# A change to a kernel

A Trainium2 kernel in Tile. Each change is traced through the code before it is run; then its result is given, and at the end why.

## The reference

~~~python
import math
import jax, jax.numpy as jnp
from jax import lax
import numpy as np
D_MODEL = 1024
BATCH = 1
SEQ = 512
DEPTH = 2
N_MIXERS = 2
N_POOL_LAYERS = (DEPTH + 1) // 2
N_ATTN_LAYERS = DEPTH // 2
ALPHA = (2.0 * DEPTH) ** 0.25
BETA = (8.0 * DEPTH) ** -0.25
LN_EPS = 1e-5
POOL_WINDOWS = (2, 4, 8, 16)
N_GROUPS = len(POOL_WINDOWS)
GROUP_W = D_MODEL // N_GROUPS
HEAD_DIM = 64
N_HEADS = D_MODEL // (2 * HEAD_DIM)
V_DIM = 2 * HEAD_DIM
D_ATTN = N_HEADS * V_DIM
Q_BLOCK = 128
NUM_BUCKETS = 32
MAX_EXACT = NUM_BUCKETS // 2
MAX_DISTANCE = 128
D_FF = ((int(math.ceil(8 * D_MODEL / 3)) + 255) // 256) * 256
kernel_name = "hybrid_pool_diffattn_deepnorm"
def _layernorm(x, g, b):
    xf = x.astype(jnp.float32)
    mu = jnp.mean(xf, axis=-1, keepdims=True)
    var = jnp.mean(jnp.square(xf - mu), axis=-1, keepdims=True)
    y = (xf - mu) * lax.rsqrt(var + LN_EPS)
    return (y * g.astype(jnp.float32) + b.astype(jnp.float32)).astype(x.dtype)
def _multiscale_pool(x, w, scale):
    B, S, D = x.shape
    xg = x.astype(jnp.float32).reshape(B, S, N_GROUPS, GROUP_W)
    cs = jnp.pad(jnp.cumsum(xg, axis=1), ((0, 0), (1, 0), (0, 0), (0, 0)))
    t = jnp.arange(S)
    pooled = []
    for g, win in enumerate(POOL_WINDOWS):
        hi = cs[:, 1:, g]
        lo = jnp.pad(cs[:, :S + 1 - win, g], ((0, 0), (win - 1, 0), (0, 0)))
        cnt = jnp.minimum(t + 1, win).astype(jnp.float32)[None, :, None]
        pooled.append((hi - lo) / cnt)
    pooled = jnp.stack(pooled, axis=2)
    mixed = jnp.einsum('bsgc,gcd->bsgd', pooled - xg, w.astype(jnp.float32))
    return (mixed.reshape(B, S, D) * scale.astype(jnp.float32)).astype(x.dtype)
def _rel_bucket(rel):
    n = jnp.maximum(rel, 0)
    is_small = n < MAX_EXACT
    nf = jnp.maximum(n, 1).astype(jnp.float32)
    large = MAX_EXACT + (jnp.log(nf / MAX_EXACT) / math.log(MAX_DISTANCE / MAX_EXACT)
                         * (NUM_BUCKETS - MAX_EXACT)).astype(jnp.int32)
    large = jnp.minimum(large, NUM_BUCKETS - 1)
    return jnp.where(is_small, n, large)
def _diff_attention(x, w_qkv, w_o, lam_p, subln_g, rel_table, lambda_init):
    B, S, D = x.shape
    qkv = x @ w_qkv
    q, k, v = jnp.split(qkv, 3, axis=-1)
    q = q.reshape(B, S, N_HEADS, 2, HEAD_DIM).transpose(0, 2, 3, 1, 4)
    k = k.reshape(B, S, N_HEADS, 2, HEAD_DIM).transpose(0, 2, 3, 1, 4)
    v = v.reshape(B, S, N_HEADS, V_DIM).transpose(0, 2, 1, 3)
    lp = lam_p.astype(jnp.float32)
    lam = (jnp.exp(jnp.sum(lp[0] * lp[1])) - jnp.exp(jnp.sum(lp[2] * lp[3])) + lambda_init)
    sm_scale = HEAD_DIM ** -0.5
    outs = []
    for qb in range(S // Q_BLOCK):
        q0 = qb * Q_BLOCK
        kend = q0 + Q_BLOCK
        s = jnp.einsum('bhcqd,bhckd->bhcqk', q[:, :, :, q0:kend], k[:, :, :, :kend]).astype(jnp.float32) * sm_scale
        rel = (q0 + jnp.arange(Q_BLOCK))[:, None] - jnp.arange(kend)[None, :]
        bias = rel_table[_rel_bucket(rel)].astype(jnp.float32).transpose(2, 0, 1)
        s = jnp.where(rel >= 0, s + bias[None, :, None], -jnp.inf)
        p = jax.nn.softmax(s, axis=-1)
        a = p[:, :, 0] - lam * p[:, :, 1]
        outs.append(jnp.einsum('bhqk,bhkv->bhqv', a.astype(v.dtype), v[:, :, :kend]))
    o = jnp.concatenate(outs, axis=2).astype(jnp.float32)
    o = o * lax.rsqrt(jnp.mean(jnp.square(o), axis=-1, keepdims=True) + LN_EPS)
    o = o * subln_g.astype(jnp.float32) * (1.0 - lambda_init)
    o = o.transpose(0, 2, 1, 3).reshape(B, S, D_ATTN).astype(x.dtype)
    return o @ w_o
def _swiglu(x, w_gate, w_up, w_down):
    return (jax.nn.silu(x @ w_gate) * (x @ w_up)) @ w_down
def setup_inputs(seed: int = 0) -> dict:
    key = jax.random.key(seed)
    ks = jax.random.split(key, 20)
    f32 = jnp.float32
    nrm = lambda k, s: jax.random.normal(k, s, f32)
    x = nrm(ks[0], (BATCH, SEQ, D_MODEL))
    pool_w = nrm(ks[1], (N_POOL_LAYERS, N_GROUPS, GROUP_W, GROUP_W)) * (GROUP_W ** -0.5) * BETA
    pool_scale = 1.0 + 0.02 * nrm(ks[2], (N_POOL_LAYERS, D_MODEL))
    w_qk = nrm(ks[3], (N_ATTN_LAYERS, D_MODEL, 2 * D_ATTN)) * (D_MODEL ** -0.5)
    w_v = nrm(ks[4], (N_ATTN_LAYERS, D_MODEL, D_ATTN)) * (D_MODEL ** -0.5) * BETA
    w_qkv = jnp.concatenate([w_qk, w_v], axis=-1)
    w_o = nrm(ks[5], (N_ATTN_LAYERS, D_ATTN, D_MODEL)) * (D_ATTN ** -0.5) * BETA
    lam_p = 0.1 * nrm(ks[6], (N_ATTN_LAYERS, 4, HEAD_DIM))
    subln_g = 1.0 + 0.02 * nrm(ks[7], (N_ATTN_LAYERS, V_DIM))
    rel_table = 0.5 * nrm(ks[8], (NUM_BUCKETS, N_HEADS))
    w_gate = nrm(ks[9], (DEPTH, D_MODEL, D_FF)) * (D_MODEL ** -0.5) * BETA
    w_up = nrm(ks[10], (DEPTH, D_MODEL, D_FF)) * (D_MODEL ** -0.5) * BETA
    w_down = nrm(ks[11], (DEPTH, D_FF, D_MODEL)) * (D_FF ** -0.5) * BETA
    ln_mix_g = 1.0 + 0.02 * nrm(ks[12], (DEPTH, D_MODEL))
    ln_mix_b = 0.02 * nrm(ks[13], (DEPTH, D_MODEL))
    ln_ffn_g = 1.0 + 0.02 * nrm(ks[14], (DEPTH, D_MODEL))
    ln_ffn_b = 0.02 * nrm(ks[15], (DEPTH, D_MODEL))
    return {"x": x, "pool_w": pool_w, "pool_scale": pool_scale, "w_qkv": w_qkv, "w_o": w_o,
            "lam_p": lam_p, "subln_g": subln_g, "rel_table": rel_table, "w_gate": w_gate,
            "w_up": w_up, "w_down": w_down, "ln_mix_g": ln_mix_g, "ln_mix_b": ln_mix_b,
            "ln_ffn_g": ln_ffn_g, "ln_ffn_b": ln_ffn_b}
def reference(x, pool_w, pool_scale, w_qkv, w_o, lam_p, subln_g, rel_table, w_gate,
              w_up, w_down, ln_mix_g, ln_mix_b, ln_ffn_g, ln_ffn_b):
    for i in range(DEPTH):
        j = i // N_MIXERS
        if i % N_MIXERS == 0:
            h = _multiscale_pool(x, pool_w[j], pool_scale[j])
        else:
            lambda_init = 0.8 - 0.6 * math.exp(-0.3 * i)
            h = _diff_attention(x, w_qkv[j], w_o[j], lam_p[j], subln_g[j], rel_table, lambda_init)
        x = _layernorm(ALPHA * x + h, ln_mix_g[i], ln_mix_b[i])
        x = _layernorm(ALPHA * x + _swiglu(x, w_gate[i], w_up[i], w_down[i]), ln_ffn_g[i], ln_ffn_b[i])
    return x
_drawn_inputs = setup_inputs
def setup_inputs(seed=0):
    import zlib
    import numpy as np
    out = dict(_drawn_inputs(seed))
    spreads = {}
    factors = {'pool_scale': 8.0, 'subln_g': 8.0}
    for name, (base, spread) in spreads.items():
        noise = np.random.default_rng([zlib.crc32(name.encode()), seed]).standard_normal(out[name].shape)
        drawn = base * np.exp(spread * noise) if base else spread * noise
        out[name] = __import__('jax').numpy.asarray(drawn.astype(out[name].dtype))
    for name, factor in factors.items():
        out[name] = (out[name] * factor).astype(out[name].dtype)
    return out
~~~

## The kernel

This version passes the check below. Parts that the changes do not touch are left out, as marked.

~~~python
import math
from contextlib import ExitStack
import ml_dtypes
import numpy as np
import concourse.bass as bass
import concourse.tile as tile
from concourse import mybir
from concourse._compat import with_exitstack
from concourse.masks import make_identity
F32 = mybir.dt.float32
F32R = mybir.dt.float32r
BF16 = mybir.dt.bfloat16
AF = mybir.ActivationFunctionType
ALU = mybir.AluOpType
P = 128
S = 512
D = 1024
FF = 2816
DEPTH = 2
KB = D // P
SB = S // P
FB = FF // P
HEADS = 8
HD = 64
WINDOWS = (2, 4, 8, 16)
GW = D // 4
ALPHA = (2.0 * DEPTH) ** 0.25
EPS = 1e-5
LAMBDA_INIT = 0.8 - 0.6 * math.exp(-0.3 * 1)
NUM_BUCKETS = 32
MAX_EXACT = 16
MAX_DISTANCE = 128
MASKED = -1.0e30
LINE = 640
NEAR = 512
BAND = 144
OFF = [0, 128, 384, 768]
AOFF = [896, 256, 640, 0]
AW = 1408
NSC = 1280
WBUFS = 6
RAWS = 5
HALF = FB // 2
DOWN = ("P1", "Q5", "P6", "Q3", "P7", "P2", "Q4")
SPLIT = (3, 4, 5, 6, 7, 8, 9, 10)
EARLY = (1, 0)
PRE = SPLIT[:2]
SUMS = 1
NO_SUMS = (3, 3, 10)
SPARED = {2: 6}
ORDER = "f0 f1 f2 f3 p3 f4 p4 f5 p5 p6 p7 p8 p9 p10".split()
def units(layer):
    todo = [(u[0], int(u[1:])) for u in ORDER]
    return [u for u in todo if u[0] == "p" or u[1] >= EARLY[layer]]
def lookahead(k, p):
    return 4 if k in PRE else 6
AFFINE = {("P6", 2): (0, 1), ("P6", 3): (1, 1), ("Q3", 1): (2, 0), ("Q3", 2): (3, 0)}
GATE = ("P1", "Q5", "P6", "Q3", "P7", "P2", "Q4")
BEGUN = ("P6", "Q5", "P7", "Q3", "Q4")
PAIRS = [(0, 2), (2, 2), (4, 2), (6, 2), (8, 2), (10, 1)]
@with_exitstack
def trunk(ctx, tc, x, wall, pscale, lam_p, subln, table, lng, lnb, band, first, onehot, out):
    nc = tc.nc
    keep = ctx.enter_context(tc.tile_pool(name="keep", bufs=1))
    ps = ctx.enter_context(tc.tile_pool(name="ps", bufs=8, space=bass.MemoryType.PSUM))
    dram = ctx.enter_context(tc.tile_pool(name="dram", bufs=1, space=bass.MemoryType.DRAM))
    def bank(name):
        return ps.tile([P, 512], F32, tag="bank", name=name)
    xt = keep.tile([P, 2, 2, KB, 256], F32R, name="xt")
    def region(name):
        return keep.tile([P, 8192], F32R, tag="region", name=name)
    pooled = region("pooled").rearrange("p (i k t) -> p i k t", i=2, k=KB)
    ph, pl = pooled[:, 0], pooled[:, 1]
    def weight_pair(name):
        return tuple(
            keep.tile([P, 1024], F32R, tag=f"w{q}", name=f"{name}{q}", bufs=WBUFS) for q in "hl"
        )
    first_pair = weight_pair("pw0")
    res = keep.tile([P, SB, D], F32, name="res")
    def load_x(s):
        for d in range(2):
            c = slice(d * 512, (d + 1) * 512)
            nc.sync.dma_start(out=res[:, s, c], in_=x[s * P : (s + 1) * P, c])
    parts = {}
    raws = {}
    fetched = [0]
    divided = [0]
    attn = 2 + 3 * FB
    vrow = {c: attn + 2 * c for c in range(4)}
    qrow = attn + 8
    def rows_of_ffn(layer, c):
        g = list(range(c, c + 2 * EARLY[layer]))
        g += [c + 4 * k + i for k in PRE for i in (0, 3)]
        for kind, i in units(layer):
            g += [c + 2 * i + j for j in range(2)] if kind == "f" else [c + 4 * i + j for j in range(4)]
        return g + list(range(c + 2 * FB, c + 3 * FB))
    order_of_rows = (
        [vrow[0], vrow[0] + 1, vrow[3], vrow[3] + 1, qrow, qrow + 1, vrow[0], vrow[0] + 1]
        + [qrow + 2, qrow + 3, vrow[2], vrow[2] + 1]
        + list(range(qrow + 4, qrow + 2 * HEADS))
    )
    rows_of_wall = [0, 1] + rows_of_ffn(0, 2)
    attn = len(rows_of_wall)
    rows_of_wall += order_of_rows + list(range(qrow + 2 * HEADS, qrow + 3 * HEADS))
    rows_of_wall += rows_of_ffn(1, qrow + 3 * HEADS)
    total = len(rows_of_wall)
    added = {attn + 6 + r: vrow[1] + r for r in range(2)}
    by_dma = {attn + c for c in (9, *range(12, 24))}
    def fetch(upto):
        while fetched[0] < min(upto, total):
            c = fetched[0]
            raws[c] = keep.tile([P, 1024], F32, tag="raw", name=f"raw{c}", bufs=RAWS)
            nc.sync.dma_start(out=raws[c], in_=wall[rows_of_wall[c]])
            if c in added:
                nc.gpsimd.dma_start(out=raws[c], in_=wall[added[c]], accum_op=ALU.add)
            fetched[0] += 1
    def split(dst_h, dst_l, src, scale=1.0, low=None):
        if scale != 1.0:
            nc.scalar.mul(dst_h, src, scale)
            nc.vector.scalar_tensor_tensor(
                dst_l, src, scale, dst_h.bitcast(F32), op0=ALU.mult, op1=ALU.subtract
            )
        else:
            nc.scalar.copy(dst_h, src)
            (low or nc.vector).tensor_tensor(dst_l, src, dst_h.bitcast(F32), op=ALU.subtract)
    def ready(upto, low=None):
        while divided[0] < min(upto, total):
            c = divided[0]
            fetch(c + RAWS)
            h, l = weight_pair(f"w{c}")
            raw = raws.pop(c)
            if c in by_dma:
                nc.scalar.copy(h, raw)
                nc.scalar.mul(l, raw, -1.0)
                nc.gpsimd.dma_start(
                    out=l, in_=wall[rows_of_wall[c]].bitcast(F32R), accum_op=ALU.add
                )
            else:
                split(h, l, raw, low=low)
            parts[c] = (h, l)
            divided[0] += 1
    def weights(c):
        ready(c + 1)
        return parts[c]
    def mm3(acc, a, b, start, stop):
        (ah, al), (bh, bl) = a, b
        nc.tensor.matmul(acc, ah, bh, start=start, stop=False)
        nc.tensor.matmul(acc, ah, bl, start=False, stop=False)
        nc.tensor.matmul(acc, al, bh, start=False, stop=stop)
    ident = keep.tile([P, P], F32, name="ident")
    make_identity(nc, ident)
    mhalf = keep.tile([P, 1], F32, name="mhalf")
    nc.gpsimd.memset(mhalf, -0.5)
    eps_t = keep.tile([P, 1], F32, name="eps_t")
    nc.gpsimd.memset(eps_t, EPS)
    gT = keep.tile([P, 2 * DEPTH, KB], F32, name="gT")
    bT = keep.tile([P, 2 * DEPTH, KB], F32, name="bT")
    def x_at(k, lo, hi):
        if hi - lo > 256:
            return tuple(xt[:, :, i, k, :] for i in range(2))
        a = lo // 256
        return tuple(xt[:, a, i, k, lo - 256 * a : hi - 256 * a] for i in range(2))
    def wide(acc, lo, hi):
        return acc.rearrange("p (a b) -> p a b", a=2) if hi - lo > 256 else acc[:, lo:hi]
    gbs = {}
    def load_gb(n):
        gb = keep.tile([P, 2, D], F32, tag="gb", name=f"gb{n}")
        nc.sync.dma_start(out=gb[:, 0, :], in_=lng[n : n + 1, :].broadcast_to([P, D]))
        nc.sync.dma_start(out=gb[:, 1, :], in_=lnb[n : n + 1, :].broadcast_to([P, D]))
        gbs[n] = gb
    def residual(s, d, acc, scale=ALPHA):
        z = res[:, s, d * 512 : (d + 1) * 512]
        nc.vector.scalar_tensor_tensor(z, z, scale, acc, op0=ALU.mult, op1=ALU.add)
    stats = {}
    def stat(n, s, d):
        if (n, s) not in stats:
            stats[n, s] = keep.tile([P, 2, 6], F32, tag="st", name=f"st{n}_{s}", bufs=4)
        nc.vector.bn_stats(stats[n, s][:, d, :], res[:, s, d * 512 : (d + 1) * 512])
    scales = {}
    def spread_of(n, s):
        mv = keep.tile([P, 2], F32, tag="mv", name=f"mv{n}_{s}", bufs=2)
        nc.vector.bn_aggr(mv, stats.pop((n, s)))
        rs = keep.tile([P, 1], F32, tag="rs", name=f"rs{n}_{s}", bufs=2)
        nc.vector.tensor_scalar(rs, mv[:, 1:2], scalar1=EPS, scalar2=None, op0=ALU.add)
        nc.gpsimd.tensor_tensor(rs, rs, mhalf, op=ALU.pow)
        scales[n, s] = (mv, rs)
    def norm(n, s, done=None):
        if (n, s) not in scales:
            spread_of(n, s)
        mv, rs = scales.pop((n, s))
        z = res[:, s, :]
        if not done:
            nc.vector.tensor_scalar(
                z, z, scalar1=mv[:, 0:1], scalar2=rs, op0=ALU.subtract, op1=ALU.mult
            )
            return
        gb = gbs[n]
        halves = [slice(d * 512, (d + 1) * 512) for d in range(2)]
        for c in halves:
            nc.vector.scalar_tensor_tensor(
                z[:, c], z[:, c], mv[:, 0:1], gb[:, 0, c], op0=ALU.subtract, op1=ALU.mult
            )
        for c in halves:
            nc.vector.scalar_tensor_tensor(
                z[:, c], z[:, c], rs, gb[:, 1, c], op0=ALU.mult, op1=ALU.add
            )
            done(s, c)
    def affine(n, s, d=None):
        c = slice(0, D) if d is None else slice(d * 512, (d + 1) * 512)
        z = res[:, s, c]
        gb = gbs[n]
        nc.vector.tensor_tensor(z, z, gb[:, 0, c], op=ALU.mult)
        nc.vector.tensor_tensor(z, z, gb[:, 1, c], op=ALU.add)
    turns = {}
    def transposed(n, s):
        turns[n, s] = [bank(f"pt{n}_{s}_{i}") for i in range(2)]
        for kk in range(KB):
            nc.tensor.transpose(
                turns[n, s][kk // 4][:, kk % 4 * P : (kk % 4 + 1) * P],
                res[:, s, kk * P : (kk + 1) * P],
                ident,
            )
    def turned(n, s, kept=None):
        for i, pt in enumerate(turns.pop((n, s))):
            if kept:
                y = kept[i][:, :, s % 2 * P : (s % 2 + 1) * P]
            else:
                y = keep.tile([P, 4, P], F32, tag="y", name=f"y{n}_{s}_{i}", bufs=2)
            for k in range(4):
                kk = 4 * i + k
                nc.scalar.activation(
                    y[:, k, :],
                    pt[:, k * P : (k + 1) * P],
                    AF.Identity,
                    bias=bT[:, n, kk : kk + 1],
                    scale=gT[:, n, kk : kk + 1],
                )
            o = (s % 2) * P
            split(*(xt[:, s // 2, j, 4 * i : 4 * i + 4, o : o + P] for j in range(2)), y)
    def turned_apart(n, s):
        o = (s % 2) * P
        pts = turns.pop((n, s))
        ys = [
            keep.tile([P, 4, P], F32, tag="y", name=f"y{n}_{s}_{i}", bufs=2) for i in range(2)
        ]
        hs, ls = (
            [xt[:, s // 2, j, 4 * i : 4 * i + 4, o : o + P] for i in range(2)] for j in range(2)
        )
        def affine_of(i, k):
            kk = 4 * i + k
            return pts[i][:, k * P : (k + 1) * P], bT[:, n, kk : kk + 1], gT[:, n, kk : kk + 1]
        def in_full(i):
            for k in range(4):
                a, bias, scale = affine_of(i, k)
                nc.vector.tensor_scalar(
                    ys[i][:, k, :], a, scalar1=scale, scalar2=bias, op0=ALU.mult, op1=ALU.add
                )
# ... lines 258 to 265 left out
    def turn(n, s, kept=None):
        transposed(n, s)
        turned(n, s, kept)
    flip, flipped = transposed, turned
    def two_rows(c):
        return wall[vrow[c] : vrow[c] + 2].rearrange("r p t -> p r t")
    talls = []
    def tall_step(step):
        if step == 0:
            talls.append(keep.tile([P, 2, D], F32, tag="gb", name="tall"))
            nc.sync.dma_start(out=talls[0], in_=two_rows(0))
        else:
            nc.gpsimd.dma_start(out=talls[0], in_=two_rows(step), accum_op=ALU.add)
    lines = dram.tile([HEADS, LINE], F32, name="lines")
    ctx.enter_context(tc.manual_schedule())
    with tc.tile_pool(name="pool", bufs=1) as pp:
        bnd = pp.tile([P, 4, BAND], BF16, name="bnd")
        nc.scalar.dma_start(out=bnd, in_=band)
        load_x(0)
        d0 = pp.tile([16, 4, 16], F32, name="d0")
        nc.scalar.dma_start(out=d0, in_=first)
        scrow = pp.tile([1, D], F32, name="scrow")
# ... lines 288 to 294 left out
        tb = pp.tile([33, HEADS], F32, name="tb")
        nc.gpsimd.memset(tb, MASKED)
        nc.sync.dma_start(out=tb[:32, :], in_=table)
        oh_ = pp.tile([33, NEAR], F32, name="oh_")
# ... lines 299 to 301 left out
        fh = pp.tile([P, 4, 256], F32R, name="fh")
        bh = pp.tile([P, 4, 512], F32R, name="bh")
        fl = pp.tile([P, 4, 256], F32R, name="fl")
# ... lines 305 to 311 left out
        )
        def split_x(s, d, low=None):
            c = slice(d * 512, (d + 1) * 512)
            split(xnh[:, s, c], xnl[:, s, c], res[:, s, c], low=low)
        one = pp.tile([1, P], F32R, name="one")
        nc.gpsimd.memset(one.bitcast(F32), 1.0)
        sch = pp.tile([1, D], F32R, name="sch")
        scl = pp.tile([1, D], F32R, name="scl")
# ... lines 320 to 332 left out
        def scale_weights(c):
            raw = raws[c]
            for j in range(2):
                r = raw[:, j * 512 : (j + 1) * 512].rearrange("p (k e) -> p k e", k=2)
                nc.vector.tensor_tensor(
                    r,
                    r,
                    scb[c][:, j * GW : (j + 1) * GW].unsqueeze(1).to_broadcast([P, 2, GW]),
                    op=ALU.mult,
                )
        def pool_weights(c):
            h, l = weight_pair(f"pw{c}") if c else first_pair
            split(h, l, raws.pop(c))
            pw.append((h, l))
            divided[0] += 1
        mm = nc.tensor.matmul
        def xk(t, s, k):
            return t[:, s, k * P : (k + 1) * P]
        made = {(0, g): bank(f"pool0_{g}") for g in range(4)}
        def spread():
            for c in range(2):
                scb.append(bank(f"sc{c}"))
                cc = slice(c * 512, (c + 1) * 512)
                mm(scb[c], one, sch[:, cc], start=True, stop=False)
                mm(scb[c], one, scl[:, cc], start=False, stop=True)
        def low(t, ks):
            parts = ((xnh, fh), (xnh, fl), (xnl, fh)) if t == 0 else ((xnh, bh), (xnl, bh))
            for d in range(2):
                for e, (a, b) in enumerate(parts):
                    for k in ks[4 * d : 4 * d + 4]:
                        g = k // 2
                        mm(
                            made[0, g][:, (k % 2) * 256 : (k % 2 + 1) * 256],
                            xk(a, t, k), b[:, g, 0:256], start=t == e == k % 2 == 0,
                            stop=t == 1 and e == 1 and k % 2 == 1, skip_group_check=True,
                        )
        def high(blocks, ks):
            for s in blocks:
                c = (3 - s) * P
                for k in ks:
                    g = k // 2
                    o = made[1, g][:, (k % 2) * 256 : (k % 2 + 1) * 256]
                    b = bh[:, g, c : c + 256]
                    mm(o, xk(xnh, s, k), b, start=s == 1 and k % 2 == 0, stop=False)
                    mm(o, xk(xnl, s, k), b, start=False, stop=s == 3 and k % 2 == 1)
        def split_pooled(half, *groups):
            for g in groups:
                c = slice(half * 256, (half + 1) * 256)
                split(
                    ph[:, 2 * g : 2 * g + 2, c],
                    pl[:, 2 * g : 2 * g + 2, c],
                    made[half, g].rearrange("p (k t) -> p k t", k=2),
                )
        mixes = {}
        def mixed(s, *ds):
            if s not in mixes:
                mixes[s] = [bank(f"mix{s}_{d}") for d in range(2)]
            acc = mixes[s]
            for g in [2 * d + i for d in ds for i in range(2)]:
                h, l = pw[g // 2]
                o = acc[g // 2][:, (g % 2) * GW : (g % 2 + 1) * GW]
                for k in range(2):
                    kk = 2 * g + k
                    c0 = (g % 2) * 512 + k * GW
                    mm3(
                        o,
                        (ph[:, kk, s * P : (s + 1) * P], pl[:, kk, s * P : (s + 1) * P]),
                        (h[:, c0 : c0 + GW], l[:, c0 : c0 + GW]),
                        k == 0,
                        k == 1,
                    )
        def summed(s, *ds):
            for d in ds:
                residual(s, d, mixes[s][d])
                stat(0, s, d)
        split_x(2, 0, nc.gpsimd)
        split_x(2, 1, nc.gpsimd)
        low(0, range(8))
        spread()
        low(1, range(8))
        for g in range(4):
            made[1, g] = bank(f"pool1_{g}")
        scale_weights(0)
        split_pooled(0, 0, 1)
        high((1, 2), range(4))
        scale_weights(1)
        pool_weights(0)
        split_pooled(0, 2, 3)
        high((1, 2), range(4, 8))
        split_x(3, 0, nc.gpsimd)
        split_x(3, 1)
        pool_weights(1)
        mixed(0, 0)
        high((3,), range(8))
        mixed(0, 1)
        mixed(1, 0, 1)
        ready(3, nc.gpsimd)
        summed(0, 0)
        split_pooled(1, 0, 1)
        mixed(2, 0)
        summed(0, 1)
        spread_of(0, 0)
        split_pooled(1, 2, 3)
        norm(0, 0)
        tbh = pp.tile([33, HEADS], F32R, name="tbh")
        tbl = pp.tile([33, HEADS], F32R, name="tbl")
        ohr = pp.tile([33, NEAR], F32R, name="ohr")
        line = pp.tile([HEADS, LINE], F32, name="line")
        far = pp.tile([HEADS, 1], F32, name="far")
        nc.gpsimd.memset(line[:, NEAR:], 0.0)
        split(tbh, tbl, tb)
        nc.scalar.copy(ohr, oh_)
        transposed(0, 0)
        mixed(2, 1)
        mixed(3, 0)
        lines_bank = bank("lines")
        mm(lines_bank[:HEADS], tbh, ohr, start=True, stop=False)
        mm(lines_bank[:HEADS], tbl, ohr, start=False, stop=True)
        summed(1, 0, 1)
        spread_of(0, 1)
        residual(2, 0, mixes[2][0])
        norm(0, 1)
        transposed(0, 1)
        mixed(3, 1)
        turned(0, 0)
        turned_apart(0, 1)
        ready(4)
        stat(0, 2, 0)
        summed(2, 1)
        spread_of(0, 2)
        ready(5)
        norm(0, 2)
        ready(6)
        summed(3, 0, 1)
        spread_of(0, 3)
        ready(7)
        norm(0, 3)
        nc.scalar.copy(far, lines_bank[:HEADS, NEAR - 1 :])
        nc.scalar.activation(
            line[:, :NEAR], lines_bank[:HEADS], AF.Identity, bias=far, scale=-1.0
        )
        nc.scalar.dma_start(out=lines, in_=line)
        load_gb(0)
    base = [2]
    ROWS = [slice(k, k + n) for k, n in PAIRS]
    def ffn(layer, late):
        n = 2 * layer + 1
        final = n == 2 * DEPTH - 1
        c0 = base[0]
        c1 = c0 + 2 * FB + 2 * len(PRE)
        down = min(rows_of_wall[c0:c1]) + 2 * FB
        early = EARLY[layer]
        tt = nc.vector.tensor_tensor
        with tc.tile_pool(name=f"ffn{layer}", bufs=1) as fp:
            hid = fp.tile([P, FB, S], F32, name=f"hid{layer}")
            xs = region(f"xs{layer}").rearrange("p (m i k t) -> p m i k t", m=4, i=2, k=4)
            order = [k + j * HALF for k in range(HALF) for j in range(2)]
            tsum = dram.tile([4, len(PAIRS), P, 1024], F32, name=f"tsum{layer}")
            ssum = dram.tile([P, 2, 2, HALF, 256], F32, name=f"ssum{layer}")
            def block(i, b):
                if PAIRS[i][1] == 2:
                    return wall[down + 4 * i + b]
                return wall[down + 20 + b // 2][:, (b % 2) * 512 : (b % 2 + 1) * 512]
            items = [(p, i) for p in DOWN for i in range(len(PAIRS))]
            made, drops, prepared = {}, {}, [0, 0]
            fetched_items = [0]
            held = [fetched[0] - divided[0]]
            def fetch_item(j):
                p, i = items[j]
                w = 512 * PAIRS[i][1]
                t = keep.tile([P, 1024], F32, tag="raw", name=f"r{layer}_{j}", bufs=RAWS)[:, :w]
                src = {"P1": 0, "P2": 2, "Q3": 3}
                if p in src:
                    nc.sync.dma_start(out=t, in_=block(i, src[p]))
                else:
                    m = {"Q5": 0, "P6": 3, "P7": 1, "Q4": 2}[p]
                    nc.sync.dma_start(out=t, in_=tsum[m, i, :, :w])
                drops[j] = t
            def refill():
                while held[0] < RAWS:
                    if fetched[0] < c1:
                        fetch(fetched[0] + 1)
                    elif fetched_items[0] < len(items):
                        fetch_item(fetched_items[0])
                        fetched_items[0] += 1
                    else:
                        return
                    held[0] += 1
            chunks, number, steps = [], {}, []
            def step(kind, j):
                if kind == "cast" and steps and steps[-1][0] == "low":
                    steps.insert(len(steps) - 1, (kind, j))
                else:
                    steps.append((kind, j))
            def plain_chunk(key, c):
                number[key] = len(chunks)
                chunks.append((c, ()))
                step("cast", number[key])
                step("low", number[key])
            row = [c0]
            def rows(count):
                row[0] += count
                return range(row[0] - count, row[0])
            def plain_chunks(f):
                for i, c in enumerate(rows(2)):
                    plain_chunk((f, i), c)
            def pair_chunks(k):
                c = rows(4)
                todo = [(c[0], ()), (c[0], (c[0], c[1])), (c[0], (c[0], c[2])), (c[2], ())]
                todo += [(c[1], (c[1], c[2])), (c[3], ()), (c[0], (c[0], c[3]))]
                begun = k in PRE
                for p in BEGUN if begun else GATE:
                    m = GATE.index(p)
                    number[k, m, "pair"] = len(chunks)
                    chunks.append(todo[m])
                if not begun:
                    step("cast", number[k, 0, "pair"])
                order_of = (
                    "sum 1, cast 1, sum 4, cast 3, cast 4, low 1, sum 2, cast 2, low 2, low 4, "
                    "low 3, sum 6, cast 6, low 6"
                    if begun else
                    "low 0, sum 1, cast 1, sum 4, cast 3, cast 4, low 1, sum 2, cast 2, low 3, "
                    "low 2, sum 6, cast 5, cast 6, low 4, low 5, low 6"
                )
                for w in order_of.split(", "):
                    steps.append((w[:-2], number[k, int(w[-1]), "pair"]))
            for f in range(early):
                plain_chunks(f)
            for k in PRE:
                for m, c in zip((0, 5), rows(2)):
                    plain_chunk((k, m, "pair"), c)
            for kind, i in units(layer):
                (plain_chunks if kind == "f" else pair_chunks)(i)
            uses = {}
            for kind, j in steps:
                c, pair = chunks[j]
                for d in pair if kind == "sum" else (c,):
                    uses[d] = (kind, j)
            halves = {j: parts[c0 + j] for j in range(divided[0] - c0)}
            finished = set(halves)
            while steps and steps[0][1] in finished:
                steps.pop(0)
            steps = [w for w in steps if w[1] not in finished]
            def advance(upto, strict=False):
                upto = min(upto, len(chunks))
                while not all(j in finished for j in range(upto)):
                    kind, j = steps.pop(1 if strict and steps[0][1] >= upto else 0)
                    c, pair = chunks[j]
                    refill()
                    t = raws[c]
                    if kind == "sum":
                        tt(t, raws[pair[0]], raws[pair[1]], op=ALU.add)
                    elif kind == "cast":
                        halves[j] = weight_pair(f"g{layer}_{j}")
                        nc.scalar.copy(halves[j][0], t)
                    else:
                        h, l = halves[j]
                        tt(l, t, h.bitcast(F32), op=ALU.subtract)
                        finished.add(j)
                    for d in set((c,) + pair):
                        if uses[d] == (kind, j):
                            raws.pop(d)
                            held[0] -= 1
            def ahead(upto):
                advance(upto)
                if upto > len(chunks):
                    prepare(upto - len(chunks), upto - len(chunks))
            def product(acc, j, lo, hi, apart=None):
                h, l = halves[j]
                if apart:
                    for i, (w, e, ks) in enumerate(apart):
                        for k in ks:
                            nc.tensor.matmul(
                                wide(acc, lo, hi), (h, l)[w][:, k * P : (k + 1) * P],
                                x_at(k, lo, hi)[e], start=i == 0 and k == ks[0],
                                stop=i == len(apart) - 1 and k == ks[-1],
                            )
                    return
                for k in range(KB):
                    mm3(
                        wide(acc, lo, hi),
                        (h[:, k * P : (k + 1) * P], l[:, k * P : (k + 1) * P]),
                        x_at(k, lo, hi),
                        k == 0,
                        k == KB - 1,
                    )
            def gated(f, pg, pu):
                sg = keep.tile([P, S], F32, tag="y", name=f"sg{layer}_{f}", bufs=2)
                nc.scalar.activation(sg, pg, AF.Silu)
                tt(hid[:, f, :], sg, pu, op=ALU.mult)
            def quarter(a, i, b):
                return xt[:, a, i, 4 * b : 4 * b + 4, :]
            def spare(row):
                return hid[:, row : row + 2, :].rearrange("p r (a t) -> p (r a) t", a=2)
            second_half = spare(3), spare(14)
            def sums_of_x():
                r0, r1 = second_half
                r2, r3 = spare(5), spare(16)
                def whole(t, a, b):
                    tt(t, quarter(a, 0, b).bitcast(F32), quarter(a, 1, b).bitcast(F32), op=ALU.add)
                def high(m, t):
                    nc.scalar.copy(xs[:, m, 0], t)
                def low(m, t):
                    tt(xs[:, m, 1], t, xs[:, m, 0].bitcast(F32), op=ALU.subtract)
                whole(r2, 0, 0)
                yield
                whole(r3, 0, 1)
                yield
                tt(r1, r0, r1, op=ALU.subtract)
                high(0, r1)
                tt(r0, r2, r0, op=ALU.subtract)
                high(2, r0)
                yield
                tt(r2, r1, r2, op=ALU.subtract)
                high(1, r2)
                low(0, r1)
                yield
                tt(r3, r3, r2, op=ALU.add)
                high(3, r3)
                low(1, r2)
                yield
                low(2, r0)
                yield
                low(3, r3)
                yield
            terms = {}
            rows_of = hid.rearrange("p (j k) t -> p j k t", j=2)
            def term_slice(k):
                return slice(k % 2 * 512, (k % 2 + 1) * 512)
            def load_terms(k):
                if k < HALF - 1:
                    c = down + 4 * (k // 2)
                    src = wall[c : c + 4][:, :, term_slice(k)].rearrange("(j r) p t -> p j r t", j=2)
                else:
                    src = wall[down + 20 : down + 22].rearrange("j p (r t) -> p j r t", r=2)
                if k == 1:
                    t = rows_of[:, :, 7:9, :]
                elif k % 2 == 0 and k < HALF - 1:
                    t = rows_of[:, :, 9:11, :]
                else:
                    t = keep.tile([P, 2, 2, 512], F32, tag="gb", name=f"b{layer}_{k}")
                for j in range(2):
                    nc.gpsimd.dma_start(out=t[:, j], in_=src[:, j])
                nc.gpsimd.dma_start(out=t[:, 0], in_=src[:, :, 1], accum_op=ALU.add)
                terms[k] = t
            def sum_terms(k):
                t = terms.pop(k)
                tt(t[:, 1, 1], t[:, 0, 0], t[:, 1, 1], op=ALU.add)
                tt(t[:, 1, 0], t[:, 1, 1], t[:, 1, 0], op=ALU.add)
                yield
                dst = tsum[:, k // 2, :, term_slice(k)].rearrange("(j r) p t -> p j r t", j=2)
                for j in range(2):
                    nc.scalar.dma_start(out=dst[:, j], in_=t[:, j])
                if k + 2 < HALF - 1 and k != 1:
                    load_terms(k + 2)
                if k == HALF - 2:
                    load_terms(HALF - 1)
            summed_rows = [0]
            behind = []
            def weight_sums():
                g = sum_terms(summed_rows[0])
                summed_rows[0] += 1
                next(g)
                behind.append(g)
            def sum_hidden(k):
                first, second = hid[:, k, :256], hid[:, k, 256:]
                a12, a22 = hid[:, k + HALF, :256], hid[:, k + HALF, 256:]
                u = fp.tile([P, 2, 256], F32, tag="u", name=f"u{layer}_{k}", bufs=1)
                v = fp.tile([P, 2, 2, 256], F32R, tag="v", name=f"v{layer}_{k}", bufs=2)
                tt(u[:, 0, :], first, second, op=ALU.subtract)
                tt(second, second, a22, op=ALU.subtract)
                tt(u[:, 1, :], a12, first, op=ALU.subtract)
                tt(u[:, 1, :], u[:, 1, :], second, op=ALU.add)
                yield
                nc.scalar.copy(v[:, :, 0, :], u)
                yield
                tt(v[:, :, 1, :], u, v[:, :, 0, :].bitcast(F32), op=ALU.subtract)
                yield
                nc.scalar.dma_start(out=ssum[:, :, :, k, :], in_=v.bitcast(F32))
            def catch_up():
                for g in list(behind):
                    if next(g, g) is g:
                        behind.remove(g)
            def split_item(j):
                w = 512 * PAIRS[items[j][1]][1]
                h, l = (t[:, :w] for t in weight_pair(f"d{layer}_{j}"))
                split(h, l, drops.pop(j))
                made[j] = (h, l)
            def left(j):
                p, i = items[j]
                r, m = ROWS[i], PAIRS[i][1]
                o = 2 * (j % 2)
                t = xs[:, j // 2 % 4, :, o : o + m, :]
                if p in ("P7", "Q3"):
                    nc.gpsimd.dma_start(out=t.bitcast(F32), in_=ssum[:, 0 if p == "P7" else 1, :, r, :])
                else:
                    q = slice(r.start + HALF, r.stop + HALF)
                    src = {
                        "P1": hid[:, r, :256], "Q5": hid[:, r, 256:], "P6": hid[:, r, :256],
                        "P2": hid[:, q, :256], "Q4": hid[:, q, 256:],
                    }[p]
                    if p == "P6":
                        tt(src, hid[:, r, 256:], src, op=ALU.subtract)
                    split(t[:, 0], t[:, 1], src)
                made[j] += (t[:, 0], t[:, 1])
            def prepare(upto, lefts):
                while prepared[0] < min(upto, len(items)):
                    refill()
                    split_item(prepared[0])
                    held[0] -= 1
                    prepared[0] += 1
                while prepared[1] < min(lefts, len(items)):
                    left(prepared[1])
                    prepared[1] += 1
            accs = [(bank(f"g{layer}_{f}"), bank(f"u{layer}_{f}")) for f in range(early)]
            load_terms(0)
            load_terms(1)
            sums = sums_of_x()
            def both(t):
                return t.rearrange("p (f t) -> p f t", f=2)
            def half_product(acc, j, left, start, stop, high_first=False):
                h, l = halves[j]
                xh, xl = left
                terms_of = ((h, xh), (h, xl), (l, xh))
                places = [(f, kk) for f in range(2) for kk in range(4)]
# ... lines 758 to 784 left out
            def turn_late():
                if products[0] in late:
                    turn(n - 1, late[products[0]], second_half)
                products[0] += 1
# ... lines 789 to 824 left out
            def plain(f):
# ... lines 826 to 835 left out
                if f < SB:
                    affine(n - 1, f, f // 2)
                if f not in NO_SUMS:
                    weight_sums()
                if f == 3:
# ... lines 841 to 843 left out
            def strassen(k):
# ... lines 845 to 850 left out
                def tile_of(i):
                    return keep.tile([P, S], F32, tag="y", name=f"sg{layer}_{k}_{i}", bufs=2)
                for p in BEGUN if begun else GATE:
# ... lines 854 to 883 left out
                    elif p == "Q4":
                        tt(first, both(g0), first, op=ALU.mult)
                        tt(second, both(g1), second, op=ALU.mult)
                if k not in NO_SUMS[1:]:
                    weight_sums()
                if k not in SPARED:
# ... lines 890 to 895 left out
            def store(s, c):
                nc.sync.dma_start(out=out[s * P : (s + 1) * P, c], in_=res[:, s, c])
            def add_to(s, d, acc, scale=1.0, op=ALU.add):
                z = res[:, s, d * 512 : (d + 1) * 512]
                nc.vector.scalar_tensor_tensor(z, z, scale, acc, op0=ALU.mult, op1=op)
# ... lines 901 to 988 left out
    def attention():
        n = 2
        with tc.tile_pool(name="attn", bufs=1) as ap:
            lp = ap.tile([P, 4, HD], F32, tag="bias", name="lp", bufs=2)
# ... lines 993 to 996 left out
            gcol = ap.tile([P, 1], F32, name="gcol")
            nc.sync.dma_start(out=gcol, in_=subln.rearrange("o p -> p o"))
            ones = ap.tile([P, P], F32R, name="ones")
            nc.gpsimd.memset(ones.bitcast(F32), 1.0)
            nlam = ap.tile([P, 1], F32, name="nlam")
            vals = ap.tile([P, SB, D], F32, name="vals")
# ... lines 1003 to 1006 left out
            def quarter_tile(tag, name):
                if tag[0] == "p":
                    t = ap.tile([P, NSC], F32, tag=tag, name=name)
                else:
                    t = ap.tile([P, AW], F32R, tag=tag, name=name).bitcast(F32)
                return t[:, :1024].rearrange("p (k t) -> p k t", k=4)
            r0, r1, r2, r3 = (quarter_tile(t, f"r{t}") for t in ("p0", "p1", "ah", "al"))
            def scalars():
                lj = ap.tile([P, HD], F32, name="lj")
                le = ap.tile([P, 2], F32, name="le")
# ... lines 1017 to 1041 left out
            def take(count):
                c = where[0]
                where[0] += count
                return [weights(c + i) for i in range(count)]
# ... lines 1046 to 1061 left out
            def part(half, side, s):
                return vals[:, 2 * half + s, side * 512 : (side + 1) * 512]
            def split_values(h):
                vh = ap.tile([P, SB, P], F32R, tag="vh", name=f"vh{h}")
                vl = ap.tile([P, SB, P], F32R, tag="vl", name=f"vl{h}")
                split(vh, vl, vals[:, :, h * P : (h + 1) * P])
                vs[h] = (vh, vl)
            def query(acc, w):
                wh, wl = w
                for k in range(KB):
                    mm3(
                        wide(acc, 0, S),
                        (wh[:, k * P : (k + 1) * P], wl[:, k * P : (k + 1) * P]),
                        x_at(k, 0, S),
                        k == 0,
                        k == KB - 1,
                    )
            def split_query(h, nm, acc):
                if h == 0:
                    tags = (("sqh", F32R), ("sql", F32R)) if nm == "q" else (("sq", F32), ("rso", F32))
                    hh, ll = (ap.tile([P, S], d, tag=t, name=f"{nm}{t}") for t, d in tags)
                    if nm == "k":
                        hh, ll = hh.bitcast(F32R), ll.bitcast(F32R)
                else:
                    hh, ll = (slots[6 if nm == "q" else 7][:, i, :] for i in range(2))
                split(hh, ll, acc, -(HD**-0.5) if nm == "q" else 1.0)
                qk[h, nm] = (hh, ll)
            def load_bias(h):
                t = ap.tile([P, S], F32, tag="bias", name=f"bias{h}", bufs=2)
                row = lines[h : h + 1, :]
                nc.sync.dma_start(
                    out=t,
                    in_=bass.AP(
                        tensor=row.tensor,
                        offset=row.offset + 1,
                        ap=[[1, P], [1, S]],
                    ),
                )
                biases[h] = t
            def start_scores(h):
                soft[h] = [ap.tile([P, NSC], F32, tag=f"p{c}", name=f"p{c}_{h}") for c in range(2)]
                mn = ap.tile([P, 4, 2], F32, tag="mn", name=f"mn{h}", bufs=2)
                sm = ap.tile([P, 4, 2], F32, tag="sm", name=f"sm{h}", bufs=2)
                w1 = ap.tile([P, 4], F32, tag="w1", name=f"w1_{h}", bufs=2)
                mid[h] = (mn, sm, w1)
# ... lines 1107 to 1140 left out
            def combine(h, q):
                _, sm, w1 = mid[h]
                p0, p1 = soft[h]
                r = slice(OFF[q], OFF[q] + (q + 1) * P)
                nc.vector.reciprocal(sm[:, q, :], sm[:, q, :])
                nc.vector.tensor_scalar(
                    p1[:, r], p1[:, r], scalar1=sm[:, q, 1:2], scalar2=nlam,
                    op0=ALU.mult, op1=ALU.mult,
                )
                nc.vector.scalar_tensor_tensor(
                    p0[:, r], p0[:, r], sm[:, q, 0:1], p1[:, r], op0=ALU.mult, op1=ALU.add
                )
# ... lines 1153 to 1167 left out
            def mix(h):
# ... lines 1169 to 1179 left out
                sq = ap.tile([P, S], F32, tag="sq", name=f"sq{h}")
                sh = ap.tile([P, S], F32R, tag="sqh", name=f"sqh{h}")
                sl = ap.tile([P, S], F32R, tag="sql", name=f"sql{h}")
                nc.scalar.activation(sq, acc, AF.Square)
                split(sh, sl, sq, low=nc.gpsimd if h < HEADS - 1 else None)
                outs[h] = (acc, sh, sl)
            def root(h):
                acc, sh, sl = outs[h]
                ss = bank(f"ss{h}")
                nc.tensor.matmul(ss, ones, sh, start=True, stop=False)
                nc.tensor.matmul(ss, ones, sl, start=False, stop=True)
                rs = ap.tile([P, S], F32, tag="rso", name=f"rso{h}")
                nc.scalar.activation(rs, ss, AF.Ln, bias=eps_t, scale=1.0 / (2 * HD))
                nc.scalar.activation(rs, rs, AF.Exp, scale=-0.5)
                outs[h] = (acc, rs)
            def scaled(h):
                acc, rs = outs[h]
                nc.vector.scalar_tensor_tensor(rs, acc, gcol, rs, op0=ALU.mult, op1=ALU.mult)
                oh, ol = (slots[h if h < 6 else 16 + h][:, i, :] for i in range(2))
                split(oh, ol, rs)
                outs[h] = (oh, ol)
# ... lines 1201 to 1215 left out
            def whole_x(t, a, b):
                nc.vector.tensor_tensor(
                    t, xt[:, a, 0, 4 * b : 4 * b + 4].bitcast(F32),
                    xt[:, a, 1, 4 * b : 4 * b + 4].bitcast(F32), op=ALU.add,
                )
            def high(m, t):
                nc.scalar.copy(sums[:, m, 0], t)
            def low(m, t):
                nc.vector.tensor_tensor(
                    sums[:, m, 1], t, sums[:, m, 0].bitcast(F32), op=ALU.subtract
                )
            def combined(t, a, b, op):
                nc.vector.tensor_tensor(t, a, b, op=op)
            def pair_of(name, raw):
                h, l = weight_pair(name)
                split(h, l, raw)
                return h, l
# ... lines 1233 to 1257 left out
            for s in range(2):
                nc.scalar.copy(part(0, 0, s), vb[s])
            low(3, r0)
            low(0, r2)
            wide6 = [pair_of(f"vt{r}", tall[:, r]) for r in range(2)]
            nc.gpsimd.dma_start(out=tall, in_=two_rows(3), accum_op=ALU.add)
# ... lines 1264 to 1276 left out
            for r in range(2):
                values("P7", r, va, wide7[r])
            low(1, r1)
            wide4 = [pair_of(f"vu{r}", tall[:, r]) for r in range(2)]
            for s in range(2):
                nc.scalar.copy(part(1, 1, s), va[s])
            low(2, r3)
            load_gb(1)
            ready(where[0] + 2)
# ... lines 1286 to 1294 left out
            ah, al = (ap.tile([P, AW], F32R, tag=t, name=t) for t in ("ah", "al"))
# ... lines 1296 to 1383 left out
def buckets(rel):
    nn = np.maximum(rel, 0)
    nf = np.maximum(nn, 1).astype(np.float32)
    large = MAX_EXACT + (
        np.log(nf / np.float32(MAX_EXACT)) / np.float32(math.log(MAX_DISTANCE / MAX_EXACT))
        * np.float32(NUM_BUCKETS - MAX_EXACT)
    ).astype(np.int32)
    return np.where(nn < MAX_EXACT, nn, np.minimum(large, NUM_BUCKETS - 1))
# ... lines 1392 to 1408 left out
    def cols(m, width):
        k, n = m.shape
        return m.reshape(k // P, P, n // width, width).transpose(2, 1, 0, 3)
# ... lines 1412 to 1443 left out
def kernel(**inputs):
# ... lines 1445 to 1468 left out
    args = [
        nc.dram_tensor(n, a.shape, mybir.dt.from_np(a.dtype), kind="ExternalInput").ap()
        for n, a in arrays.items()
    ]
    args.append(nc.dram_tensor("out", (S, D), F32, kind="ExternalOutput").ap())
# ... lines 1474 to 1478 left out
~~~

## The check

Each version is built for the chip and then run in the instruction-level simulator with its race detector on. The run must end, and the outputs must be finite and agree with the reference within bounds. A version can fail by a data race, a semaphore race, a deadlock, NaN or inf, wrong values, a read of memory that it has not written, or a refusal by the build. The simulator fills memory that was never written with NaN and refuses most reads of bytes that still belong to an earlier tile. Tile gives a tile its slot at its first write; tiles of one tag take their slots in the order in which the code first writes them, while other ready work may be reordered; a deadlock over slots is found when the kernel is built.

## Change 1, to the kernel above

~~~diff
--- before.py
+++ after.py
@@ -46,7 +46,7 @@
 EARLY = (1, 0)
 PRE = SPLIT[:2]
 SUMS = 1
-NO_SUMS = (3, 3, 10)
+NO_SUMS = (3, 3, 4)
 SPARED = {2: 6}
 ORDER = "f0 f1 f2 f3 p3 f4 p4 f5 p5 p6 p7 p8 p9 p10".split()
 def units(layer):
~~~

### Trace

1. The diff has one hunk. `NO_SUMS = (3, 3, 10)` becomes `(3, 3, 4)`. It is read in `plain` (`if f not in NO_SUMS`) and in `strassen` (`if k not in NO_SUMS[1:]`). Both guard `weight_sums()`, which touches `terms`, the "gb" tag, rows of `hid`, and the DRAM tile `tsum`.

2. What one call does. `g = sum_terms(summed_rows[0])`, then `summed_rows[0] += 1`, then `next(g)` runs the two additions. The second part, run by `catch_up`, writes `tsum[:, k // 2, :, term_slice(k)]` and calls `load_terms(k + 2)`. It calls `load_terms(HALF - 1)` at k = 9. The row comes from a counter, so the number of calls decides which rows are summed. HALF is 22 // 2 = 11, so rows 0..10 are needed.

3. Calls before the change. `ORDER` holds f0..f5 and p3..p10. In `plain`, 3 and 10 are excluded, leaving f0, f1, f2, f4, f5: five calls. In `strassen`, `NO_SUMS[1:]` is (3, 10), leaving p4..p9: six calls. The total is 11, exactly HALF. This count holds in layer 0 too, although `EARLY[0]` takes f0 out of `units(0)`; the call for f0 is in a left-out part.

4. Calls after the change. In `plain`, 3 and 4 are excluded: f0, f1, f2, f5, four calls. In `strassen`, (3, 4) is excluded: p5..p10, six calls. The total is 10, so the counter takes 0..9. Row 10 is never given to `sum_terms` by these sites.

5. Could another printed line sum row 10? `weight_sums` appears only at the two guards, and `sum_terms` only inside it. Parts of `ffn` (901 to 988), `plain` and `strassen` are left out. The passing version already reached 11 calls, and a twelfth in a left-out line would ask for `terms.pop(11)`, which `load_terms` never fills. An unseen unconditional call beyond these 11 therefore does not fit the old count.

6. Who reads row 10's place? Row 10 has `k // 2` = 5 and `term_slice(10)` = 0:512. `PAIRS[5]` is (10, 1), so `fetch_item` uses w = 512. For Q5, P6, P7 and Q4 it issues `nc.sync.dma_start(out=t, in_=tsum[m, i, :, :w])` with i = 5, which is columns 0:512 of pair 5. The only writer of those bytes is the row-10 store. `tsum{layer}` is a fresh DRAM tile per layer with its own name, so layer 0 supplies nothing either. The read meets bytes never written. `split_item` then casts them and they feed the down product.

7. Does the delay also disturb rows that are summed? The old row at each site: f4 row 3, p4 row 4, f5 row 5, p5 row 6, p6 row 7, p7 row 8, p8 row 9, p9 row 10. The new one: f5 row 3, p5 row 4, p6 row 5, p7 row 6, p8 row 7, p9 row 8, p10 row 9.

8. Even rows are held in `rows_of[:, :, 9:11, :]`, which is hid rows 9, 10, 20 and 21. `sum_hidden(k)` takes hid rows k and k + HALF as the products of unit k, so p9 fills rows 9 and 20. Row 8's terms are loaded once row 6 is stored, now after p7. They are still waiting when p9 fills rows 9 and 20, and are summed only at the end of p9. In the old order row 8 was summed after p7, ahead of p9. So finite wrong values also arise, both in row 8's sums and in hid rows 10 and 21 if the stores and loads cross p10. The exact writing lines in `strassen` are left out, so this remains secondary.

9. Slots: the "gb" tile for row 10 is written by `load_terms(10)` and simply never read. It has no later accessor to wait for, so later users of "gb" are not blocked. Tile orders the DMA against the overlaps in `hid`, so no race is added. Space and operand shapes do not change.

10. Does the row-9 store still happen? Its second half needs a `catch_up` after p10, in left-out code. Whether or not it runs, row 10 stays absent.

11. Weighing: the absent row 10 is certain on every schedule, since no write of `tsum` pair 5 exists in either layer before Q5's sixth item reads it. The simulator holds NaN there, so E is the nearby alternative label, with the unwritten read as its origin. The overwritten terms in step 8 give finite errors that NaN would cover. The forecast is a failure by a read of memory that was never written.

Verdict before the run: it reads memory that it has not written, or goes out of bounds (chance of passing: 2 in 100).

### Result

The version produced NaN or inf.

~~~text
NonfiniteError: tsum0_539 has 65536 nan elements, 100%
~~~

## Trying a fix

Steps 4 and 6 found this fault: ten calls leave row 10 unsummed. The message's `tsum0_539` is layer 0's `tsum`, and its 65536 NaN elements, 100% of the access, are 128 x 512, the size of the `w = 512` read of pair 5.

~~~diff
--- before.py
+++ after.py
@@ -47,5 +47,5 @@
 PRE = SPLIT[:2]
 SUMS = 1
-NO_SUMS = (3, 3, 4)
+NO_SUMS = (3, 4, 10)
 SPARED = {2: 6}
 ORDER = "f0 f1 f2 f3 p3 f4 p4 f5 p5 p6 p7 p8 p9 p10".split()
@@ -836,5 +836,5 @@
                 if f < SB:
                     affine(n - 1, f, f // 2)
-                if f not in NO_SUMS:
+                if f not in NO_SUMS[:1]:
                     weight_sums()
                 if f == 3:
~~~

`plain` now skips only f3 and `strassen` skips p4 and p10, so f0, f1, f2, f4, f5, p3 and p5 to p9 give 11 calls. p4 stays without a sum, as the change wanted. Rows 3 and 4 move one site earlier, to p3 and f4; row 5 onward keeps its old sites, which also removes step 8's overwrite. The risk is that p3 needs `terms[3]`, likely loaded under the left-out `if f == 3:` lines. Chance of passing: 86 in 100.

The patched version passed the check.

The pass shows that `terms[3]` is loaded before p3's sum; that `if f == 3:` loads it was a guess at left-out lines. The patch cures the fault: 5 + 6 = 11 calls reach row 10. p4 stays without a sum, but f4 gets back the sum that the change took from it, p10's new sum is given up and p3 takes one. Keeping `(3, 3, 4)` with only the guard in `plain` narrowed also counts 11, but is untried. The patched version was not run on a chip.

## Why change 1 failed

The deciding rule comes from the code: `weight_sums` takes its row from the counter `summed_rows`, so each of the HALF = 11 rows needs one call, whichever unit makes it. Before the change, no `f` in `ORDER` was 10, so the 10 in the tuple touched `strassen` alone; a 4 matches both guards. A chip would be harmed too: the down product would take whatever the DRAM held (not run).

The trace in hindsight. The cause was right, but the outcome was only half named: step 11 put a read of memory never written first and kept NaN as "the nearby alternative label"; the run reported NaN. Steps 4 and 6 decided it. Recounted, the 11 and 10 calls and the shifted rows of step 7 hold.

Step 8's "Even rows are held in `rows_of[:, :, 9:11, :]`" is false for row 10: `k < HALF - 1` sends it to the "gb" tile, as step 9 says. Step 8 also names the wrong rows of `hid` for its second harm: the load of row 8 comes before its sum, so nothing of row 8 is written into rows 10 and 21 after p10, while its sum into `t[:, 1, 0]` overwrites hid row 20, which p9 has just filled. That late sum is a second fault, which this run did not show; it is inferred, since the lines of `strassen` that fill the rows are left out. The patched version sums row 8 after p7, as the first kernel does, so it lacks it.

Step 2's "calls `load_terms(k + 2)`" is too broad: the condition `k + 2 < HALF - 1 and k != 1` leaves out row 1 and rows 8 to 10, so row 3 is loaded from a left-out line.

Steps 3, 5, 8 and 10 leaned on left-out lines. The result settles step 5's doubt: no unseen call filled row 10 in layer 0.

To carry over. When a change alters a skip list that guards a counter-driven call, count the calls over the whole order and compare with the rows that later reads expect; then check whether the shifted calls still precede reuse of their buffers.
